# A change to a kernel

A Trainium2 kernel in raw Bass. Each change is traced through the code before it is run; then its result is given, and at the end why.

## The inputs

From the reference program:

~~~python
D_MODEL = 1024
BATCH = 1
SEQ = 1024
DEPTH = 1
DEC_BATCH = 1
DEC_SEQ = 256
PAST_LEN = 128
HEAD_DIM = 64
N_HEADS = 8
N_KV_HEADS = 2
GQ = N_HEADS // N_KV_HEADS
Q_DIM = N_HEADS * HEAD_DIM
KV_DIM = N_KV_HEADS * HEAD_DIM
WINDOW = 128
BLK = 128
N_BUCKETS = 32
MAX_DISTANCE = 128
D_INNER = 1024
SSD_HEAD_DIM = 64
N_SSD_HEADS = D_INNER // SSD_HEAD_DIM
N_SSD_GROUPS = 2
HPG = N_SSD_HEADS // N_SSD_GROUPS
D_STATE = 64
CHUNK = 128
CONV_WIDTH = 5
CONV_PAD = CONV_WIDTH // 2
BC_DIM = N_SSD_GROUPS * D_STATE
CONV_DIM = D_INNER + 2 * BC_DIM
N_EGROUPS = 4
EXPERTS_PER_GROUP = 4
N_EXPERTS = N_EGROUPS * EXPERTS_PER_GROUP
TOP_K_INNER = 2
D_EXPERT = 256
PLE_DIM = 256
EPS = 1e-6
SPLIT_SIZES = [Q_DIM, KV_DIM, KV_DIM, D_INNER, CONV_DIM, N_SSD_HEADS, N_SSD_HEADS, D_MODEL, D_MODEL]
IN_COLS = int(sum(SPLIT_SIZES))
SPLITS = [int(s) for s in np.cumsum(SPLIT_SIZES)[:-1]]
kernel_name = "hybrid_swa_ssd_hmoe_encoder"
~~~

The reference program's inputs, by name, type and shape:

~~~text
x_prompt: float32 [1, 1024, 1024]
x_sample: float32 [1, 256, 1024]
p_prompt: float32 [1, 1, 1024, 256]
p_sample: float32 [1, 1, 256, 256]
g_mix: float32 [1, 1024]
w_in: float32 [1, 1024, 5152]
rel_bias: float32 [32, 8]
attn_sink: float32 [1, 8]
w_attn_out: float32 [1, 512, 1024]
conv_w: float32 [1, 5, 1280]
conv_b: float32 [1, 1280]
a_log_f: float32 [1, 16]
a_log_b: float32 [1, 16]
dt_bias_f: float32 [1, 16]
dt_bias_b: float32 [1, 16]
d_skip: float32 [1, 16]
ssd_norm_g: float32 [1, 1024]
w_ssd_out: float32 [1, 1024, 1024]
w_out: float32 [1, 1024, 1024]
g_ffn: float32 [1, 1024]
router_g: float32 [1, 1024, 4]
router_g_b: float32 [1, 4]
router_e: float32 [1, 1024, 16]
router_e_b: float32 [1, 16]
w_gate_up: float32 [1, 16, 1024, 512]
w_down: float32 [1, 16, 256, 1024]
g_ple: float32 [1, 1024]
w_ple_gate: float32 [1, 1024, 1024]
w_ple_proj: float32 [1, 256, 1024]
g_final: float32 [1024]
~~~

## The kernel

This version passes the check below. Parts that the changes do not touch are left out, as marked.

~~~python
from contextlib import ExitStack
import numpy as np
import concourse.bass as bass
from concourse import mybir
F32 = mybir.dt.float32
F32R = mybir.dt.float32r
I32 = mybir.dt.int32
U32 = mybir.dt.uint32
ALU = mybir.AluOpType
ACT = mybir.ActivationFunctionType
AX = mybir.AxisListType
ds = bass.ds
P = 128
# ... lines 14 to 39 left out
U_XBC = 0
U_REST = U_XBC + 10
EARLY = 2
# ... lines 43 to 86 left out
    def sems(self, ctx, *names):
        made = [self.nc.alloc_semaphore(n) for n in names]
        self.used.extend(made)
        return made
# ... lines 91 to 97 left out
O_W = O_KEEP + 4256
# ... lines 99 to 103 left out
def weight_ring(k, tag):
    raw = k.at(f"wraw_{tag}", [P, 2, 1024], F32, O_W)
    hi = k.at(f"whi_{tag}", [P, 2, 1024], F32R, O_W + 2 * 4096)
    lo = k.at(f"wlo_{tag}", [P, 2, 1024], F32R, O_W + 4 * 4096)
    return raw, hi, lo
def split_pair(k, tag, ktiles=KT, offset=O_R1):
    hi = k.at(f"hi_{tag}", [P, ktiles, T], F32R, offset)
    lo = k.at(f"lo_{tag}", [P, ktiles, T], F32R, offset + ktiles * T * 4)
# ... lines 112 to 114 left out
def warm_up(pe, k, bank, count):
    ident = k.const[:, C_ID:C_ID + P]
    for _ in range(count):
        pe.matmul(bank.rearrange("p (a n) -> p a n", a=4), ident, ident.unsqueeze(1).to_broadcast([P, 4, P]),
                  start=True, stop=True)
class ResidentUnits:
    def __init__(self, k, tag, base, more, n_units=8, offset=O_W, slots=None, early=None):
        self.k, self.base, self.n, self.early = k, base, n_units, early
        at = slots or [offset + 4096 * j for j in range(12)] + list(more)
        self.raw = [k.at(f"{tag}_raw{n}", [P, 1024], F32, at[2 * n]) for n in range(n_units)]
        self.lo = [k.at(f"{tag}_lo{n}", [P, 1024], F32R, at[2 * n]) for n in range(n_units)]
        self.hi = [k.at(f"{tag}_hi{n}", [P, 1024], F32R, at[2 * n + 1]) for n in range(n_units)]
        self.w_in = k.sems(None, *(f"{tag}_w_in{n}" for n in range(n_units)))
        names = ("w_lo_even", "w_lo_odd") if early is None else ("w_lo_early", "w_lo_late")
        self.w_hi, *self.w_lo = k.sems(None, f"{tag}_w_hi", *(f"{tag}_{n}" for n in names))
# ... lines 130 to 134 left out
    def load_unit(self, sp, n):
        sp.dma_start(self.raw[n][:, :], self.k.d["units"][self.base + n]).then_inc(self.w_in[n], 16)
    def load(self, sp):
        for n in range(self.n):
            self.load_unit(sp, n)
    def split_hi(self, act, n):
        act.wait_ge(self.w_in[n], 16)
        act.activation(self.hi[n][:, :], self.raw[n][:, :], ACT.Copy).then_inc(self.w_hi, 1)
    def split_lo(self, eng, n):
        eng.wait_ge(self.w_hi, n + 1)
# ... lines 145 to 152 left out
        block = ctx.enter_context(nc.Block())
# ... lines 154 to 157 left out
class TileNorm:
# ... lines 159 to 165 left out
    def load(self, sp):
        sp.dma_start(self.gb[:, :], self.gain.partition_broadcast(P)).then_inc(self.g_in, 16)
# ... lines 168 to 184 left out
def pe_channel_tile(pe, out, whi, wlo, hi, lo, ktiles):
    cols = [(0, 512), (512, 512), (1024, 256)]
    for kk in range(ktiles):
        for w, h in ((whi, hi), (whi, lo), (wlo, hi)):
            for n, (c, size) in enumerate(cols):
# ... lines 190 to 198 stand in the diff
        xc = k.at("conv_out", [P, 2, T], F32, O_R2 + 4 * PADDED * 4)
# ... lines 200 to 207 stand in the diff
            "xbc_turned", "xbc_tok")
        cw_in, pads = k.sems(ctx, "cw_in", "xbc_pads")
        stored = k.sems(ctx, "xbc_stored0", "xbc_stored1")
        ch_stored, early_copied, early_stored = k.sems(ctx, "xbc_ch_stored", "early_copied", "early_stored")
        ident = k.const[:, C_ID:C_ID + P]
# ... lines 213 to 219 stand in the diff
            sp.sem_inc(stored[0], 16)
            sp.sem_inc(stored[1], 16)
            xtok = d["xtok"].rearrange("(t p) c -> p t c", p=P)
            def load(c, s):
                sp.wait_ge(w_lo, c + 1)
                sp.dma_start(raw[:, s, :], d["units"][ds(U_XBC + c, 1), :, :].rearrange("u p n -> (u p) n")
                             ).then_inc(w_in[s], 16)
# ... lines 227 to 233 stand in the diff
                    load(2 * i + s + 4, s)
                    store(2 * i + s, s)
            load(10, 0)
            load(11, 1)
            for c in (6, 7, 8):
                store(c, c % 2)
            load(12, 0)
            load(13, 1)
            store(9, 1)
# ... lines 243 to 254 stand in the diff
                act.activation(whi[:, s, :], raw[:, s, :], ACT.Copy).then_inc(w_hi, 1)
            def pad(c, s):
                act.wait_ge(mm_done, c + 3)
                act.wait_ge(conv_read, c + 1)
                act.activation(xpad[:, s, 2:2 + SEQS[0]].rearrange("p (a n) -> p a n", a=2), gp[s][:, 0:2, :], ACT.Copy)
                act.activation(xpad[:, s, SEQ2_AT + 2:SEQ2_AT + 2 + SEQS[1]], gp[s][:, 2, 0:SEQS[1]],
                               ACT.Copy).then_inc(padded, 1)
            def silu(c, s):
                act.wait_ge(conv_read, c + 3)
# ... lines 264 to 271 stand in the diff
                    pad(2 * i + s, s)
                    split(2 * i + s + 2, s, i + 2)
                    silu(2 * i + s, s)
            for s in range(2):
                pad(8 + s, s)
                split(10 + s, s, 6)
                silu(8 + s, s)
            act.wait_ge(silu_done, 12)
            act.dma_start(d["bc"].rearrange("(s p) t -> p s t", p=P), xc[:, :, :]).then_inc(ch_stored, 16)
            for n in range(EARLY):
                act.wait_ge(mm_done, 10 + n + 3)
# ... lines 283 to 297 stand in the diff
                pe.wait_ge(w_lo, c + 3)
                pe.wait_ge(padded, c + 1)
                if not first:
                    pe.wait_ge(tok_copied, 3 * c - 2)
                w = whi[:, s, :].rearrange("p (k c) -> p k c", k=KT)
                wl = wlo[:, s, :].rearrange("p (k c) -> p k c", k=KT)
                pe_channel_tile(pe, gp[s], w, wl, hi, lo, KT).then_inc(mm_done, 1)
            def turn(c, s):
                pe.wait_ge(silu_done, c + 3)
                for n, (a, m) in enumerate(GROUPS):
                    if n:
                        pe.wait_ge(tok_copied, 3 * c + n + 1)
                    for j in range(m):
                        mm = pe.transpose(turned_into(s, n)[:, j, :], xc[:, s, (a + j) * P:(a + j + 1) * P], ident)
# ... lines 312 to 319 stand in the diff
                product(2 * i + 2, 0)
                turn(2 * i + 1, 1)
# ... lines 322 to 327 left out
        def _(dve):
            dve.sem_inc(padded, 2)
            dve.sem_inc(conv_read, 2)
# ... lines 331 to 336 stand in the diff
                dve.tensor_scalar(cv[:, s, :], xpad[:, s, 0:CONV_LEN], cw[:, ds(c, 1), 0:1], cw[:, ds(c, 1), CONV:CONV + 1],
                                  ALU.mult, ALU.add).then_inc(conv_step, 1)
# ... lines 339 to 343 left out
            def tokens(c, s, i):
                dve.wait_ge(stored[s], 16 * (i + 1))
                for n, (a, m) in enumerate(GROUPS):
                    dve.wait_ge(turned, 3 * c + n + 7)
                    dve.tensor_copy(xt[:, s, a:a + m, :], turned_into(s, n)[:, 0:m, :]).then_inc(tok_copied, 1)
            conv(0, 0)
            with dve.Fori(0, 4) as i:
                tokens(2 * i, 0, i)
                conv(2 * i + 1, 1)
                tokens(2 * i + 1, 1, i)
                conv(2 * i + 2, 0)
# ... lines 355 to 360 stand in the diff
        self.dt = k.at("ssd_dt", [P, NT, 32], F32, o)
        self.dta = k.at("ssd_dta", [P, NT, 32], F32, o + 1280)
        self.minus = k.at("ssd_minus_dta", [P, NT, 32], F32, o + 2560)
        self.ln_dt = k.at("ssd_ln_dt", [P, NT, 32], F32, o + 3840)
        self.e0 = k.at("ssd_e0", [P, 2, NT, N_SSD], F32, o + 5120)
        self.tot = k.at("ssd_tot", [P, NT, 32], F32, o + 6400)
        self.cf = k.at("ssd_cf", [P, 2, NT, N_SSD], F32, o + 7680)
        self.et = k.at("ssd_et", [P, States.STEPS, N_SSD], F32, o + 8960)
# ... lines 369 to 440 left out
        c, bank = slice(t0 * P, (t0 + m) * P), self.sums[n % 2]
# ... lines 442 to 459 left out
        for bank, at, mask, rhs in ((0, 0, C_GT, f), (0, 160, C_LT, b), (1, 0, C_ONE, q.dta[:, :, :])):
# ... lines 461 to 483 left out
class States:
# ... lines 485 to 501 left out
    def load(self, sp, s):
        if s >= 2:
            sp.wait_ge(self.mm, s - 1)
        for n in range(2):
            t = self.chunk(n, s)
            sp.dma_start(self.x[n][s % 2][:, :], self.k.d["xtok"][t * P:(t + 1) * P, 0:D + P]).then_inc(self.x_in[n][s % 2], 16)
# ... lines 508 to 551 left out
class BiasTables:
    def __init__(self, k, banks, banks_free, offset, o_slid):
# ... lines 554 to 558 left out
        (self.ones_set, self.tab_in, self.line_done, self.line_copied, self.line_stored, self.slid_in, self.flipped,
         self.copied, self.firsts) = k.sems(None, *(f"bias_{n}" for n in (
# ... lines 561 to 575 left out
    def tensor_flip(self, pe):
        pe.wait_ge(self.slid_in, 16)
        for h in range(N_HEADS):
            if h >= 2:
                pe.wait_ge(self.copied, h - 1)
# ... lines 581 to 584 left out
    def vector(self, dve, done):
# ... lines 586 to 588 left out
        for h in range(N_HEADS):
            dve.wait_ge(self.flipped, h + 1)
            dve.tensor_copy(bias[:, 0, h, :], self.bp[h % 2][:, 0:BAND]).then_inc(self.copied, 1)
        dve.wait_ge(self.copied, N_HEADS)
        dve.sem_inc(done, 1)
        for v in (1, 2):
            dve.tensor_copy(bias[:, v, :, :], bias[:, 0, :, :]).then_inc(self.firsts, 1)
# ... lines 596 to 617 stand in the diff
            sp.sem_inc(stored[1], 16)
            def load(c, s):
                sp.wait_ge(w_lo, c + 1)
                sp.dma_start(raw[:, s, :], d["units"][ds(U_REST + EARLY + c, 1), :, :].rearrange("u p n -> (u p) n")
                             ).then_inc(w_in[s], 16)
            def store(c, s):
                sp.wait_ge(copied, c + 3)
# ... lines 625 to 632 stand in the diff
                if c + 4 < n_tiles:
                    load(c + 4, c % 2)
                if c == FIRST - 2:
                    sp.wait_ge(states.free, 1)
                    sp.wait_ge(decays.rows_stored, 96)
                    states.load(sp, 0)
                    states.load(sp, 1)
                if FIRST <= c < FIRST + states.STEPS - 2:
                    states.load(sp, c - FIRST + 2)
                store(c, c % 2)
            for s in range(2):
                sp.wait_ge(stored[s], 16 * (n_tiles // 2 + 1))
        @block.scalar
        def _(act):
            act.sem_inc(copied, 2)
            act.preload_act_table_set("natural_log_exp_and_others")
            def split(c, s, n):
                act.wait_ge(w_in[s], 16 * n)
                act.wait_ge(mm_done, c + 1)
                act.activation(whi[:, s, :], raw[:, s, :], ACT.Copy).then_inc(w_hi, 1)
            def copy(c, s, n):
                act.wait_ge(mm_done, c + 3)
                act.wait_ge(stored[s], 16 * n)
                act.activation(got[:, s, 0:1024].rearrange("p (a n) -> p a n", a=2), gp[s][:, 0:2, :], ACT.Copy)
# ... lines 657 to 662 stand in the diff
            for c in range(1, n_tiles):
                copy(c, c % 2, c // 2 + 1)
                if c + 2 < n_tiles:
                    split(c + 2, c % 2, c // 2 + 2)
# ... lines 667 to 670 left out
                    decays.scalar_rows(act, 2)
                    decays.store_rows(act)
# ... lines 673 to 678 stand in the diff
            pool.sem_inc(w_lo, 4)
            def rest(c, s):
                pool.wait_ge(w_hi, c + 1)
# ... lines 682 to 695 stand in the diff
                states.carry(dve, s)
                if s + 1 < states.STEPS:
                    states.scale(dve, s + 1)
        @block.tensor
# ... lines 700 to 710 stand in the diff
            decays.tensor_rows(pe, 1)
            product(2, 0)
# ... lines 713 to 720 left out
            for c in range(8, n_tiles):
# ... lines 722 to 724 left out
def pe_token_tile(pe, out, hi, lo, t, w, c, ktiles=KT):
    for kk in range(ktiles):
        n, half = c * (ktiles // 2) + kk // 2, slice((kk % 2) * 512, (kk % 2) * 512 + 512)
        if t == 0 and kk % 2 == 0:
            w.wait_unit(pe, n)
        pe.matmul(out, hi[:, kk, :], w.hi[n][:, half], start=(kk == 0), stop=False)
# ... lines 731 to 741 stand in the diff
        xn = [k.at(f"z_xn{s}", [P, D], F32, O_R2 + (8 + s) * 4096) for s in range(2)]
        norm = TileNorm(k, "zn", d["g_mix"], O_R2 + 10 * 4096, O_KEEP + 3008)
# ... lines 744 to 748 left out
        banks = ctx.enter_context(nc.psum_tensor("z_banks", [P, 3, 512], F32))
        tp = banks[:, 0:2, :].rearrange("p a (b n) -> p (a b) n", n=P)
        dp = ctx.enter_context(nc.psum_tensor("dt_p", [P, NT, 32], F32))
# ... lines 752 to 762 stand in the diff
                if t >= 2:
                    sp.wait_ge(norm.normed, t - 1)
                sp.dma_start(xin[t % 2][:, :], d["x"][t * P:(t + 1) * P, :]).then_inc(x_in[t % 2], 16)
            def store(n):
                g, c = TILES[n]
                t0, m = GROUPS[g]
                sp.wait_ge(silued, n + 1)
                sp.dma_start(d["zch"][t0:t0 + m, :, c * P:(c + 1) * P].rearrange("t p i -> p t i"),
                             zt[:, n % 4, 0:m * P].rearrange("p (t i) -> p t i", t=m)).then_inc(stored[n % 4], 16)
            load(0)
            load(1)
            norm.load(sp)
            w.load(sp)
            sp.dma_start(wd_raw[:, :, :], d["w_dt"]).then_inc(wd_in, 16)
            load(2)
            load(3)
            for n in range(len(TILES)):
# ... lines 780 to 785 stand in the diff
        def _(act):
            def square(t):
# ... lines 788 to 793 left out
            def split(t):
                act.wait_ge(turned, t + 1)
                act.activation(of_tile(hi, t), tp, ACT.Copy).then_inc(hi_s, 1)
            def silu(n):
                size = GROUPS[TILES[n][0]][1] * P
                act.wait_ge(tile_done, n + 1)
                if n >= 4:
                    act.wait_ge(stored[n % 4], 16 * (n // 4))
                act.activation(zt[:, n % 4, 0:size], zp[n % 4][:, 0:size], ACT.Silu).then_inc(silued, 1)
            act.preload_act_table(ACT.Silu)
            square(0)
            square(1)
            split(0)
            for n in range(4):
                w.split_hi(act, n)
            split(1)
            square(2)
            for n in range(4, 8):
                w.split_hi(act, n)
            square(3)
# ... lines 814 to 819 stand in the diff
                    square(TURNS[at] + 2)
                if n == 20:
                    act.wait_ge(dt_done, 1)
                    act.activation(dt_ch[:, 0:SEQS[0]].rearrange("p (a n) -> p a n", a=2), banks[0:32, 0:2, :], ACT.Copy)
                    act.activation(dt_ch[:, SEQS[0]:T], banks[0:32, 2, 0:SEQS[1]], ACT.Copy).then_inc(dt_copied, 1)
# ... lines 825 to 837 left out
        def _(pe):
            def turn(t):
                pe.wait_ge(norm.normed, t + 1)
                if t:
                    pe.wait_ge(lo_s, t)
                for c in range(KT):
                    mm = pe.transpose(tp[:, c, :], xn[t % 2][:, c * P:(c + 1) * P], ident)
                mm.then_inc(turned, 1)
            def product(n):
                g, ct = TILES[n]
                t0, m = GROUPS[g]
                pe.wait_ge(lo_s, t0 + m)
                if n >= 4:
                    pe.wait_ge(silued, n - 3)
# ... lines 852 to 860 left out
                mm.then_inc(tile_done, 1)
# ... lines 862 to 864 left out
            for n, at in enumerate(TILES):
# ... lines 866 to 868 left out
                if n == 19:
                    pe.wait_ge(lo_s, NT)
                    pe.wait_ge(wd_l, 1)
                    pe_channel_tile(pe, banks[0:32], wd_hi, wd_lo, hi, lo, KT).then_inc(dt_done, 1)
            pe.wait_ge(dt_copied, 1)
            for n in range(NT):
                mm = pe.transpose(dp[:, n, :], dt_ch[:, n * P:(n + 1) * P], k.const[0:32, C_ID:C_ID + 32])
            mm.then_inc(dt_turned, 1)
        @block.vector
        def _(dve):
            def normed(t):
# ... lines 880 to 882 left out
                if t >= 2:
                    dve.wait_ge(turned, t - 1)
                norm.apply(dve, t, xin[t % 2][:, :], xn[t % 2][:, :])
            def rest(t):
                dve.wait_ge(hi_s, t + 1)
                dve.tensor_tensor(of_tile(lo, t), tp, of_tile(hi, t).bitcast(F32), ALU.subtract).then_inc(lo_s, 1)
            normed(0)
            normed(1)
            rest(0)
            w.split_lo(dve, 0)
            w.split_lo(dve, 2)
            rest(1)
# ... lines 895 to 897 left out
            dve.wait_ge(wd_h, 1)
            dve.tensor_tensor(wd_lo[:, :, :], wd_raw[:, :, :], wd_hi[:, :, :].bitcast(F32), ALU.subtract).then_inc(wd_l, 1)
            normed(3)
            for t in range(2, NT):
# ... lines 902 to 908 stand in the diff
    with ExitStack() as ctx:
        o = O_R1 + 10 * 4096
# ... lines 911 to 920 left out
        sp_ = ctx.enter_context(nc.psum_tensor("score_p", [P, 4, 512], F32))
        tp = [ctx.enter_context(nc.psum_tensor(f"att_tp{s}", [P, 512], F32)) for s in range(2)]
        pv_bank = ctx.enter_context(nc.psum_tensor("pv_p", [P, 512], F32))
        pv = pv_bank[:, 0:4 * (HEAD + 1)].rearrange("p (i e) -> p i e", i=4)
        ap_ = ctx.enter_context(nc.psum_tensor("att_t", [P, 4, P], F32))
        qk_in = k.sems(ctx, "qk_in0", "qk_in1")
        names = ("v_in", "v_zero", "v_turned", "v_copied", "sink_in", "sink_neg", "score_done", "scored", "step",
                 "probs", "turned", "pt_ready", "pv_done", "att_done", "att_turned", "att_hi_s",
                 "att_lo_s", "ready", "pv_step", "ones_set", "sunk")
        (v_in, v_zero, v_turned, v_copied, sink_in, sink_neg, score_done, scored, step, probs,
         turned, pt_ready, pv_done, att_done, att_turned, att_hi_s, att_lo_s, ready, pv_step, ones_set, sunk) = k.sems(
# ... lines 932 to 939 left out
        next_raw, next_hi, next_lo = ring
        next_in, next_split = k.sems(ctx, "att_next_in", "att_next_split")
        block = ctx.enter_context(nc.Block())
        @block.sync
        def _(sp):
            sp.wait_ge(v_zero, 2)
            for n in range(NT):
# ... lines 947 to 955 left out
                if n == 1:
                    for u in range(2):
                        sp.dma_start(next_raw[:, u, :], d["units"][U_AO + u]).then_inc(next_in, 16)
# ... lines 959 to 970 left out
        def _(pe):
# ... lines 972 to 982 left out
            def turn(u, i):
# ... lines 984 to 989 left out
                mm.then_inc(turned, 1)
# ... lines 991 to 1027 left out
        def _(act):
            act.dma_start(vt[:, :], d["rest"][5 * P:6 * P, :]).then_inc(v_in, 16)
# ... lines 1030 to 1036 left out
            def copy(u, i):
                j = 4 * u + i
                act.wait_ge(turned, j + 1)
                if j >= 4:
                    act.wait_ge(pv_done, j - 3)
                act.activation(pt[:, j % 4, :], tp[j % 2][:, 0:BAND], ACT.Copy).then_inc(pt_ready, 1)
            def split(n):
                act.wait_ge(att_turned, n + 1)
                act.activation(att_hi[:, :, n * P:(n + 1) * P], ap_[:, :, :], ACT.Copy).then_inc(att_hi_s, 1)
# ... lines 1046 to 1056 left out
        def _(dve):
# ... lines 1058 to 1060 left out
            def stats(u):
                b, h = u % 3, u % 2
                dve.wait_ge(score_done, u + 1)
                if u >= 3:
                    dve.wait_ge(turned, 4 * (u - 2))
# ... lines 1066 to 1089 left out
            def rest(n):
                dve.wait_ge(att_hi_s, n + 1)
                dve.tensor_tensor(att_lo[:, :, n * P:(n + 1) * P], ap_[:, :, :], att_hi[:, :, n * P:(n + 1) * P].bitcast(F32),
                                  ALU.subtract).then_inc(att_lo_s, 1)
# ... lines 1094 to 1110 left out
def stage_out_att(k, ctx, block, hi, lo, ring, early):
    nc, d = k.nc, k.d
    UNITS = KT // 2
    raw, whi, wlo = ring
    gate = [k.at(f"ao_gate{s}", [P, T], F32, O_ST + s * 5120) for s in range(2)]
    prod = [k.at(f"ao_prod{s}", [P, T], F32, O_R1 + 10 * 4096 + s * 5120) for s in range(2)]
    gp = [ctx.enter_context(nc.psum_tensor(f"ao_p{s}", [P, 3, 512], F32)) for s in range(2)]
    w_in = k.sems(ctx, "ao_w_in0", "ao_w_in1")
    g_in = k.sems(ctx, "ao_g_in0", "ao_g_in1")
    stored = k.sems(ctx, "ao_stored0", "ao_stored1")
    w_hi, w_lo, mm_done, sig, used = k.sems(ctx, *(f"ao_{n}" for n in ("w_hi", "w_lo", "mm", "sig", "used")))
    @block.sync
    def _(sp):
        def load_gate(c):
            if c >= 2:
                sp.wait_ge(used, c - 1)
            sp.dma_start(gate[c % 2][:, :], d["rest"][(6 + c) * P:(7 + c) * P, :]).then_inc(g_in[c % 2], 16)
# ... lines 1128 to 1177 left out
def stage_out_ssd(k, ctx, block, hi, lo, mixed, ring, y_lo_done, next_split, out_w):
    nc, d = k.nc, k.d
    TOKENS = ((0, 512, 8), (512, 512, 16), (1024, 256, 20))
    if True:
        raw, whi, wlo = ring
# ... lines 1183 to 1185 left out
        gp = [ctx.enter_context(nc.psum_tensor(f"so_p{s}", [P, 3, 512], F32)) for s in range(2)]
        w_in = k.sems(ctx, f"so_w_in0", f"so_w_in1")
        g_in = k.sems(ctx, f"so_g_in0", f"so_g_in1")
        w_hi, w_lo, mm_done, sig, used, prod_done, range_done, mixed_last = k.sems(
# ... lines 1190 to 1285 left out
def stage_ssd_scan(k, ctx, block, y_hi, y_lo, ring, out_att):
    nc, d = k.nc, k.d
    UNITS = 2 * NT
    if True:
# ... lines 1290 to 1475 left out
        def _(act):
# ... lines 1477 to 1499 left out
            def split(w):
                t, g = w // 2, w % 2
                act.wait_ge(normed, w + 1)
                act.activation(y_hi[:, 4 * g:4 * g + 4, t * P:(t + 1) * P], v[:, :, :], ACT.Copy).then_inc(hi_done, 1)
# ... lines 1504 to 1525 left out
        def _(dve):
# ... lines 1527 to 1560 left out
            def rest(w):
                t, g = w // 2, w % 2
                dve.wait_ge(hi_done, w + 1)
                if w == 0:
                    for n in range(2):
                        dve.wait_ge(ao_stored[n], 16 * (KT // 2))
                here = slice(t * P, (t + 1) * P)
                dve.tensor_tensor(y_lo[:, 4 * g:4 * g + 4, here], v[:, :, :], y_hi[:, 4 * g:4 * g + 4, here].bitcast(F32),
                                  ALU.subtract).then_inc(lo_done, 1)
# ... lines 1570 to 1596 left out
        self.ring = k.at("block_ring", [P, NBLK], I32, O_KEEP + 160)
        self.past = k.at("blocks_past", [P, N_EXP], I32, O_KEEP + 320)
        self.token = k.at("slot_token", [P, NBLK], I32, O_KEEP + 384)
class ExpertWeights:
    def __init__(self, k, r):
        self.k, self.r = k, r
        self.raw = [k.at(f"ex_raw{s}", [P, 6, 1024], F32, O_W + 6 * 4096 * s) for s in range(2)]
        self.lo = k.at("ex_wlo", [P, 2, 6, 1024], F32R, O_W)
        self.hi = k.at("ex_whi", [P, 2, 6, 1024], F32R, O_W + 12 * 4096)
        self.w_in = [k.sems(None, *(f"ex_w_in{s}{n}" for n in range(6))) for s in range(2)]
        self.w_hi = k.sems(None, *(f"ex_w_hi{n}" for n in range(6)))
        self.w_lo = k.sems(None, *(f"ex_w_lo{n}" for n in range(6)))
# ... lines 1609 to 1633 left out
    def load(self, sp, e, n):
        at = (e * 6 + n) * P
        w = self.k.d["experts"][at:at + P, :] if e < N_EXP else self.k.d["units"][U_PG + n]
        sp.dma_start(self.raw[e % 2][:, n, :], w).then_inc(self.w_in[e % 2][n], 16)
# ... lines 1638 to 1651 left out
def out_units(k):
    st = [O_ST + 5120 * j for j in range(4)]
    raw = [O_W + 9 * 4096, O_W + 11 * 4096, O_W, O_W + 4096, st[0], st[2], st[1], st[3]]
    hi = [O_W + 10 * 4096, O_ST + 5 * 4096] + [O_W + j * 4096 for j in (2, 4, 3, 5, 6, 7)]
    return ResidentUnits(k, "out", U_OUT, [], slots=[x for pair in zip(raw, hi) for x in pair], early=4)
def stage_out_route(k, ctx, block, mixed, hi, lo, x1, r, w, y_lo_done, gated, range_done, mixed_last, last_range):
    nc, d = k.nc, k.d
    if True:
# ... lines 1660 to 1671 left out
        tile_done, added, m_hi, m_lo, par_in, stored, turned, copied, routed = k.sems(
# ... lines 1673 to 1800 left out
def stage_route(k, ctx, block, r, ew):
    nc, d = k.nc, k.d
    if True:
# ... lines 1804 to 1813 left out
        a1, a2, both, off, w16 = (tile(n, [P, NT, N_EXP]) for n in ("a1", "a2", "both", "off", "w16"))
# ... lines 1815 to 1837 left out
        ew.tx = ctx.enter_context(nc.psum_tensor("ex_tx", [P, KT, P], F32))
# ... lines 1839 to 1841 left out
        p_in0, p_in1, p_turned, hi_s, lo_s, pp_done, pp_copied = k.sems(
# ... lines 1843 to 2036 left out
def stage_experts(k, ctx, block, r, ew, gu, banks, token_set, pp_done, pp_stored):
    nc, d = k.nc, k.d
    if True:
        raw, whi, wlo = ew.raw, ew.hi, ew.lo
# ... lines 2041 to 2052 left out
        w_lo, w_used = ew.w_lo, ew.w_used
        stored = k.sems(ctx, "ex_stored0", "ex_stored1")
# ... lines 2055 to 2113 left out
        def _(pe):
# ... lines 2115 to 2119 left out
            def gate_up(b, s):
                need, ring = ring_of(b)
# ... lines 2122 to 2132 left out
            def down(b, s):
                need, ring = ring_of(b)
# ... lines 2135 to 2167 left out
        def _(act):
# ... lines 2169 to 2172 left out
            def gate(b, s):
                act.wait_ge(w_used[3], b + 3)
                act.activation(act_t[s][:, :], gu[s][:, 0:F], ACT.Silu)
                act.activation(up[s][:, :], gu[s][:, F:2 * F], ACT.Copy).then_inc(up_copied, 1)
            def y_copy(b, s):
                act.wait_ge(w_used[5], b + 3)
                act.wait_ge(stored[s], 8 * (b - s) + 16)
                act.activation(ys[s][:, :], yp[:, :], ACT.Copy).then_inc(y_copied, 1)
            def a_split(b, s):
                act.wait_ge(a_turned, b + 1)
                act.activation(ah[s][:, :, :], ta[:, :, :], ACT.Copy)
                act.activation(asr[s][:, :, :], ta[:, :, :], ACT.Copy).then_inc(a_hi, 1)
            def store(b, s):
                act.wait_ge(y_copied, b + 2)
                act.dma_start(d["y_slots"][ds(b * P, P), :], ys[s][:, :]).then_inc(stored[s], 16)
# ... lines 2188 to 2199 left out
            act.wait_ge(stored[0], 8 * (NBLK + 1) + 16)
            act.wait_ge(stored[1], 8 * (NBLK - 1) + 16)
class GateUnits:
    def __init__(self, k, ew):
        self.k = k
        self.lo = [ew.lo[:, 0, n, :] for n in range(6)] + [k.at(f"pg_lo{n}", [P, 1024], F32R, O_W + n * 4096) for n in (6, 7)]
        self.hi = [ew.hi[:, 0, n, :] for n in range(6)] + [k.at(f"pg_hi{n}", [P, 1024], F32R, O_W + (n + 2) * 4096) for n in (6, 7)]
        self.raw = {n: k.at(f"pg_raw{n}", [P, 1024], F32, O_W + n * 4096) for n in (6, 7)}
        self.w_in = k.sems(None, "pg_w_in6", "pg_w_in7")
        self.w_hi, self.w_lo = k.sems(None, "pg_w_hi", "pg_w_lo")
    def load(self, sp):
        for n in (6, 7):
            sp.dma_start(self.raw[n][:, :], self.k.d["units"][U_PG + n]).then_inc(self.w_in[n - 6], 16)
    def split_hi(self, act, n):
        act.wait_ge(self.w_in[n - 6], 16)
        act.activation(self.hi[n][:, :], self.raw[n][:, :], ACT.Copy).then_inc(self.w_hi, 1)
    def split_lo(self, eng, n):
        eng.wait_ge(self.w_hi, n - 5)
        eng.tensor_tensor(self.lo[n][:, :], self.raw[n][:, :], self.hi[n][:, :].bitcast(F32), ALU.subtract).then_inc(self.w_lo, 1)
    def wait_unit(self, pe, n):
        if n >= 6:
            pe.wait_ge(self.w_lo, n - 5)
def stage_output(k, r, x, ew):
    nc, d = k.nc, k.d
    with ExitStack() as ctx:
        at = [O_W + (18 + t) * 4096 for t in range(14)] + [O_W + n * 4096 for n in (10, 11)] + [O_ST + n * 4096 for n in range(4)]
        hi, lo = ([k.at(f"g_{n}{t}", [P, KT, P], F32R, at[h * NT + t]) for t in range(NT)] for h, n in enumerate(("hi", "lo")))
# ... lines 2227 to 2236 left out
        combined, part, turned, hi_s, lo_s = k.sems(ctx, *(f"cm_{n}" for n in ("combined", "part", "turned", "hi", "lo")))
        tile_done, sig, gated, added, stored = k.sems(ctx, "pg_tile", "pg_sig", "pg_gated", "pg_added", "pg_stored")
        ident = k.const[:, C_ID:C_ID + P]
        block = ctx.enter_context(nc.Block())
        @block.sync
        def _(sp):
            def store(t):
                out = d["y_prompt"][0, t * P:(t + 1) * P, :] if t < QB else d["y_sample"][0, (t - QB) * P:(t - QB + 1) * P, :]
                sp.wait_ge(final.normed, t + 1)
                sp.dma_start(out, first[t][:, :]).then_inc(stored, 16)
# ... lines 2247 to 2251 left out
            for t in range(NT):
                sp.wait_ge(tile_done, t + 1)
# ... lines 2254 to 2263 left out
            sp.wait_ge(stored, 16 * NT)
# ... lines 2265 to 2288 left out
        def _(act):
            act.preload_act_table(ACT.Sigmoid)
            def square(t):
                act.wait_ge(combined, t + 1)
                if t >= 2:
                    act.wait_ge(turned, t - 1)
                norm.square(act, t, x[:, t, :], xn[t % 2][:, :])
            def split(t):
                act.wait_ge(turned, t + 1)
                act.activation(hi[t][:, :, :], tp[t % 2][:, :, :], ACT.Copy).then_inc(hi_s, 1)
# ... lines 2299 to 2303 left out
            for t in range(NT + 1):
                if t + 1 < NT:
                    split(t + 1)
                if t:
                    act.wait_ge(tile_done, t)
# ... lines 2309 to 2315 left out
        def _(pe):
            def turn(t):
                pe.wait_ge(norm.normed, t + 1)
                if t >= 2:
                    pe.wait_ge(lo_s, t - 1)
                for c in range(KT):
                    mm = pe.transpose(tp[t % 2][:, c, :], xn[t % 2][:, c * P:(c + 1) * P], ident)
                mm.then_inc(turned, 1)
            warm_up(pe, k, zp[0][:, 0:512], 6)
            turn(0)
            for t in range(NT):
                if t + 1 < NT:
                    turn(t + 1)
                pe.wait_ge(lo_s, t + 1)
# ... lines 2330 to 2333 left out
                mm.then_inc(tile_done, 1)
        @block.vector
        def _(dve):
# ... lines 2337 to 2344 left out
            def rest(t):
                dve.wait_ge(hi_s, t + 1)
                dve.tensor_tensor(lo[t][:, :, :], tp[t % 2][:, :, :], hi[t][:, :, :].bitcast(F32), ALU.subtract
                                  ).then_inc(lo_s, 1)
# ... lines 2349 to 2363 left out
            rest(0)
            w.split_lo(dve, 7)
            for t in range(NT + 1):
                if t + 1 < NT:
                    rest(t + 1)
# ... lines 2369 to 2378 left out
def build(nc, dram, upto=99):
    scratch = {
        "bc": ([2 * P, T], F32), "xtok": ([T, D + 256], F32), "rest": ([22 * P, T], F32),
# ... lines 2382 to 2388 left out
    k = Core(nc, dram)
    k.dt_raw = k.at("dt_raw", [P, NT, 32], F32, O_KEEP + 256)
# ... lines 2391 to 2401 stand in the diff
    y_hi, y_lo = split_pair(k, "y")
    mixed = k.at("mixed", [P, KT, T], F32, O_R2)
    so_ring = weight_ring(k, "so")
    with k.nc.Block() as block:
        with ExitStack() as ctx:
            def out_att(early):
                with ExitStack() as inner:
                    return stage_out_att(k, inner, block, att_hi, att_lo, ring, early)
            done = stage_ssd_scan(k, ctx, block, y_hi, y_lo, so_ring, out_att)
        out_w = out_units(k)
        with ExitStack() as ctx:
            last = stage_out_ssd(k, ctx, block, y_hi, y_lo, mixed, so_ring, *done, out_w)
# ... lines 2414 to 2416 left out
        with ExitStack() as ctx:
            stage_out_route(k, ctx, block, mixed, m_hi, m_lo, x1, r, out_w, done[0], *last)
    k.clear_semaphores()
    ew = ExpertWeights(k, r)
    with ExitStack() as ctx:
        with k.nc.Block() as block:
            gu, *rest = stage_route(k, ctx, block, r, ew)
            stage_experts(k, ctx, block, r, ew, gu, *rest)
    k.clear_semaphores()
    stage_output(k, r, x1, ew)
def _units(w_in, w_attn_out, w_ssd_out, w_out, w_ple_gate, w_ple_proj):
# ... lines 2428 to 2433 left out
    q, kk, v, z, xbc, dt, ga, gs = np.split(w_in, np.cumsum([512, 128, 128, 1024, 1280, 32, 1024]), axis=1)
    q = q.reshape(D, N_KV, GQ, HEAD).transpose(0, 2, 1, 3).reshape(D, N_HEADS * HEAD)
    ao = by_channel(w_attn_out).reshape(4, 2, P, 512).transpose(0, 2, 1, 3).reshape(4, P, 1024)
    units = [by_channel(xbc), by_channel(q), by_channel(kk), by_channel(v), by_channel(ga), by_channel(gs),
             by_token(z), ao, by_channel(w_ssd_out), by_token(w_out), by_token(w_ple_gate), by_token(w_ple_proj)]
    return np.ascontiguousarray(np.concatenate(units)), dt.reshape(KT, P, 32).transpose(1, 0, 2)
def kernel(**inputs):
# ... lines 2441 to 2444 left out
    units, w_dt = _units(a["w_in"][0], a["w_attn_out"][0], a["w_ssd_out"][0], a["w_out"][0], a["w_ple_gate"][0],
# ... lines 2446 to 2470 left out
~~~

## The check

Each version is built for the chip and then run in the instruction-level simulator with its race detector on. The run must end, and the outputs must be finite and agree with the reference within bounds. A version can fail by a data race, a semaphore race, a deadlock, NaN or inf, wrong values, a read of memory that it has not written, or a refusal by the build. The simulator fills memory that was never written with NaN and refuses most reads of bytes that still belong to an earlier tile.

## Change 1, to the kernel above

~~~diff
--- before.py
+++ after.py
@@ -190,9 +190,9 @@
                 mm = pe.matmul(out[:, n, 0:size], w[:, kk, :], h[:, kk, c:c + size],
                                start=(kk == 0 and w is whi and h is hi), stop=(kk == ktiles - 1 and w is wlo))
     return mm
-def stage_project_conv(k, hi, lo, ring):
+def stage_project_conv(k, ctx, block, hi, lo, ring, project_z):
     nc, d = k.nc, k.d
-    with ExitStack() as ctx:
+    if True:
         raw, whi, wlo = ring
         xpad = k.at("xpad", [P, 2, PADDED], F32, O_R2)
         cv = k.at("conv_acc", [P, 2, CONV_LEN], F32, O_R2 + 2 * PADDED * 4)
@@ -200,8 +200,6 @@
         xt = k.at("conv_tok", [P, 2, NT, P], F32, O_R2 + 6 * PADDED * 4)
         got = k.at("early_out", [P, EARLY, T], F32, O_ST)
         cw = k.at("conv_w", [P, 10, CONV + 1], F32, O_KEEP)
-        gp = [ctx.enter_context(nc.psum_tensor(f"xbc_p{s}", [P, 3, 512], F32)) for s in range(2)]
-        tb = [ctx.enter_context(nc.psum_tensor(f"xbc_t{s}", [P, 4, P], F32)) for s in range(2)]
         w_in = k.sems(ctx, "xbc_w_in0", "xbc_w_in1")
         w_hi, w_lo, mm_done, padded, conv_step, conv_read, silu_done, turned, tok_copied = k.sems(
             ctx, "xbc_w_hi", "xbc_w_lo", "xbc_mm", "xbc_padded", "xbc_conv_step", "xbc_conv_read", "xbc_silu",
@@ -213,7 +211,16 @@
         GROUPS = [(8, 2), (0, 4), (4, 4)]
         def turned_into(s, n):
             return gp[s][:, 2, SEQS[1]:512].rearrange("p (a n) -> p a n", n=P) if n == 0 else tb[n - 1][:, :, :]
-        block = ctx.enter_context(nc.Block())
+        def load_first(sp):
+            for n in range(2):
+                sp.dma_start(raw[:, n, :], d["units"][U_XBC + n]).then_inc(w_in[n], 16)
+        def split_first(act):
+            for n in range(2):
+                act.wait_ge(w_in[n], 16)
+                act.activation(whi[:, n, :], raw[:, n, :], ACT.Copy).then_inc(w_hi, 1)
+        z_tile, z_silued, z_stored, dt_kept = project_z(load_first, split_first)
+        gp = [ctx.enter_context(nc.psum_tensor(f"xbc_p{s}", [P, 3, 512], F32)) for s in range(2)]
+        tb = [ctx.enter_context(nc.psum_tensor(f"xbc_t{s}", [P, 4, P], F32)) for s in range(2)]
         @block.sync
         def _(sp):
             sp.dma_start(cw[:, :, :], d["conv"]).then_inc(cw_in, 16)
@@ -227,7 +234,7 @@
             def store(c, s):
                 sp.wait_ge(tok_copied, 3 * c + 6)
                 sp.dma_start(xtok[:, :, ds(c * P, P)], xt[:, s, :, :]).then_inc(stored[s], 16)
-            for c in range(4):
+            for c in (2, 3):
                 load(c, c % 2)
             with sp.Fori(0, 3) as i:
                 for s in range(2):
@@ -243,12 +250,8 @@
             for n in range(EARLY):
                 sp.wait_ge(early_copied, n + 1)
                 sp.dma_start(d["rest"][n * P:(n + 1) * P, :], got[:, n, :]).then_inc(early_stored, 16)
-            sp.wait_ge(stored[0], 96)
-            sp.wait_ge(stored[1], 96)
-            sp.wait_ge(early_stored, 16 * EARLY)
         @block.scalar
         def _(act):
-            act.preload_act_table(ACT.Silu)
             def split(c, s, n):
                 act.wait_ge(w_in[s], 16 * n)
                 act.wait_ge(mm_done, c + 1)
@@ -264,8 +267,6 @@
                 act.wait_ge(turned, 3 * c + 1)
                 act.activation(xc[:, s, 0:SEQS[0]], cv[:, s, 0:SEQS[0]], ACT.Silu)
                 act.activation(xc[:, s, SEQS[0]:T], cv[:, s, SEQ2_AT:SEQ2_AT + SEQS[1]], ACT.Silu).then_inc(silu_done, 1)
-            split(0, 0, 1)
-            split(1, 1, 1)
             act.wait_ge(pads, 1)
             with act.Fori(0, 4) as i:
                 for s in range(2):
@@ -283,15 +284,19 @@
                 act.activation(got[:, n, 0:1024].rearrange("p (a n) -> p a n", a=2), gp[n % 2][:, 0:2, :], ACT.Copy)
                 act.activation(got[:, n, 1024:T], gp[n % 2][:, 2, 0:256], ACT.Copy).then_inc(early_copied, 1)
                 split(12 + n, n, 7)
-            act.wait_ge(ch_stored, 16)
         @block.gpsimd
         def _(pool):
+            pool.sem_inc(w_lo, 2)
+            def rest(c, s):
+                pool.wait_ge(w_hi, c + 1)
+                pool.tensor_tensor(wlo[:, s, :], raw[:, s, :], whi[:, s, :].bitcast(F32), ALU.subtract).then_inc(w_lo, 1)
+            rest(0, 0)
+            rest(1, 1)
+            pool.wait_ge(z_tile, 24)
             pool.memset(xpad[:, :, :], 0.0).then_inc(pads, 1)
-            pool.sem_inc(w_lo, 2)
-            with pool.Fori(0, (12 + EARLY) // 2) as i:
+            with pool.Fori(1, (12 + EARLY) // 2) as i:
                 for s in range(2):
-                    pool.wait_ge(w_hi, 2 * i + s + 1)
-                    pool.tensor_tensor(wlo[:, s, :], raw[:, s, :], whi[:, s, :].bitcast(F32), ALU.subtract).then_inc(w_lo, 1)
+                    rest(2 * i + s, s)
         @block.tensor
         def _(pe):
             def product(c, s, first=False):
@@ -312,8 +317,9 @@
                     mm.then_inc(turned, 1)
             pe.sem_inc(mm_done, 2)
             pe.sem_inc(turned, 6)
-            warm_up(pe, k, gp[0][:, 0, :], 4)
             product(0, 0, first=True)
+            pe.wait_ge(z_silued, 24)
+            pe.wait_ge(dt_kept, 1)
             with pe.Fori(0, 4) as i:
                 product(2 * i + 1, 1)
                 turn(2 * i, 0)
@@ -331,6 +337,8 @@
             dve.sem_inc(silu_done, 2)
             dve.sem_inc(tok_copied, 3)
             dve.wait_ge(cw_in, 16)
+            for s in range(4):
+                dve.wait_ge(z_stored[s], 96)
             def conv(c, s):
                 dve.wait_ge(padded, c + 3)
                 dve.wait_ge(silu_done, c + 1)
@@ -355,6 +363,7 @@
             tokens(8, 0, 4)
             conv(9, 1)
             tokens(9, 1, 4)
+    return stored, ch_stored, early_copied, early_stored, w_lo, tok_copied
 class SsdTiles:
     def __init__(self, k):
         o = O_SSD
@@ -596,22 +605,21 @@
         dve.wait_ge(self.firsts, 2)
         dve.memset(bias[:, 1, :, 0:P], NEG)
         dve.memset(bias[:, 2, :, 2 * P:], NEG)
-def stage_project_rest(k, hi, lo, q, ring):
+def stage_project_rest(k, ctx, block, hi, lo, q, ring, xt_stored, ch_stored, early_copied, early_stored, first_lo, tok_copied):
     nc, d = k.nc, k.d
     n_tiles = 22 - EARLY
-    with ExitStack() as ctx:
+    if True:
         raw, whi, wlo = ring
         got = k.at("rest_out", [P, 2, T], F32, O_ST)
+        gp = [ctx.enter_context(nc.psum_tensor(f"rest_p{s}", [P, 3, 512], F32)) for s in range(2)]
         spare = [ctx.enter_context(nc.psum_tensor(f"rest_spare{n}", [P, 512], F32)) for n in range(2)]
         decays = Decays(k, q, spare, O_ST + 10240)
         tables = BiasTables(k, spare, decays.rows_read, O_ST + 20736, O_W + 6 * 4096)
         states = States(k, q, spare, O_ST + 10240)
         FIRST = 9
-        gp = [ctx.enter_context(nc.psum_tensor(f"rest_p{s}", [P, 3, 512], F32)) for s in range(2)]
         w_in = k.sems(ctx, "rest_w_in0", "rest_w_in1")
         stored = k.sems(ctx, "rest_stored0", "rest_stored1")
         w_hi, w_lo, mm_done, copied = k.sems(ctx, "rest_w_hi", "rest_w_lo", "rest_mm", "rest_copied")
-        block = ctx.enter_context(nc.Block())
         @block.sync
         def _(sp):
             sp.sem_inc(stored[0], 16)
@@ -625,8 +633,9 @@
                 sp.dma_start(d["rest"][ds((c + EARLY) * P, P), :], got[:, s, :]).then_inc(stored[s], 16)
             for s in range(2):
                 sp.sem_inc(w_in[s], 16)
-            load(2, 0)
-            load(3, 1)
+            for s in range(2):
+                sp.wait_ge(first_lo, 2 + 12 + s + 1)
+                load(2 + s, s)
             decays.sync(sp)
             tables.sync_tables(sp)
             for c in range(n_tiles):
@@ -657,6 +666,7 @@
                 act.activation(got[:, s, 1024:T], gp[s][:, 2, 0:256], ACT.Copy).then_inc(copied, 1)
             act.sem_inc(w_hi, 2)
             decays.scalar_first(act)
+            act.wait_ge(early_stored, 16 * EARLY)
             copy(0, 0, 1)
             split(2, 0, 2)
             decays.scalar_sums(act)
@@ -673,6 +683,7 @@
                 if FIRST < c <= FIRST + states.STEPS:
                     states.store(act, c - FIRST - 1)
             states.wait_stored(act)
+            act.wait_ge(ch_stored, 16)
             act.wait_ge(decays.rows_stored, 96)
         @block.gpsimd
         def _(pool):
@@ -682,14 +693,19 @@
                 pool.tensor_tensor(wlo[:, s, :], raw[:, s, :], whi[:, s, :].bitcast(F32), ALU.subtract).then_inc(w_lo, 1)
             rest(2, 0)
             rest(3, 1)
+            rest(4, 0)
             tables.pool_line(pool)
-            with pool.Fori(2, n_tiles // 2) as i:
+            rest(5, 1)
+            with pool.Fori(3, n_tiles // 2) as i:
                 for s in range(2):
                     rest(2 * i + s, s)
         @block.vector
         def _(dve):
             tables.vector_ones(dve)
             decays.vector(dve)
+            dve.wait_ge(ch_stored, 16)
+            for s in range(2):
+                dve.wait_ge(xt_stored[s], 96)
             tables.vector(dve, states.free)
             states.scale(dve, 0)
             for s in range(states.STEPS):
@@ -700,11 +716,16 @@
         def _(pe):
             pe.sem_inc(mm_done, 2)
             def product(c, s):
-                pe.wait_ge(w_lo, c + 3)
-                pe.wait_ge(copied, c + 1)
+                if c < 2:
+                    pe.wait_ge(first_lo, 2 + 12 + c + 1)
+                    pe.wait_ge(early_copied, c + 1)
+                else:
+                    pe.wait_ge(w_lo, c + 3)
+                    pe.wait_ge(copied, c + 1)
                 pe_channel_tile(pe, gp[s], whi[:, s, :].rearrange("p (k c) -> p k c", k=KT),
                                 wlo[:, s, :].rearrange("p (k c) -> p k c", k=KT), hi, lo, KT).then_inc(mm_done, 1)
             product(0, 0)
+            pe.wait_ge(tok_copied, 33)
             decays.tensor(pe)
             product(1, 1)
             decays.tensor_rows(pe, 0)
@@ -731,11 +752,11 @@
         pe.matmul(out, hi[:, kk, :], w.lo[n][:, half], start=False, stop=False)
         mm = pe.matmul(out, lo[:, kk, :], w.hi[n][:, half], start=False, stop=(kk == ktiles - 1))
     return mm
-def stage_norm_project_z(k, hi, lo):
+def stage_norm_project_z(k, ctx, block, hi, lo, load_next, split_next):
     nc, d = k.nc, k.d
     GROUPS = ((0, 2), (2, 4), (6, 4))
     TURNS = {(0, c): 2 + c // 2 for c in (0, 2, 4, 6)} | {(1, c): 6 + c // 2 for c in (0, 2, 4, 6)}
-    with ExitStack() as ctx:
+    if True:
         w = ResidentUnits(k, "z", U_Z, [O_R2 + 4096 * j for j in range(4)])
         zt = k.at("z_out", [P, 4, 512], F32, O_R2 + 4 * 4096)
         xin = [k.at(f"z_x{s}", [P, D], F32, O_R2 + (6 + s) * 4096) for s in range(2)]
@@ -752,11 +773,10 @@
         zp = [ctx.enter_context(nc.psum_tensor(f"z_p{b}", [P, 512], F32)) for b in range(4)]
         stored = k.sems(ctx, *(f"z_stored{s}" for s in range(4)))
         x_in = k.sems(ctx, "z_x_in0", "z_x_in1")
-        tile_done, silued, wd_in, wd_h, wd_l, dt_done, dt_copied, dt_turned, turned, hi_s, lo_s = k.sems(
-            ctx, "z_tile", "z_silu", "wd_in", "wd_h", "wd_l", "dt_done", "dt_copied", "dt_turned", "z_turned", "z_hi", "z_lo")
+        tile_done, silued, wd_in, wd_h, wd_l, dt_done, dt_copied, dt_turned, dt_kept, turned, hi_s, lo_s = k.sems(
+            ctx, "z_tile", "z_silu", "wd_in", "wd_h", "wd_l", "dt_done", "dt_copied", "dt_turned", "dt_kept", "z_turned", "z_hi", "z_lo")
         ident = k.const[:, C_ID:C_ID + P]
         TILES = [(g, c) for g in range(3) for c in range(KT)]
-        block = ctx.enter_context(nc.Block())
         @block.sync
         def _(sp):
             def load(t):
@@ -780,6 +800,9 @@
                 store(n)
                 if n % 2 == 0 and 4 + n // 2 < NT:
                     load(4 + n // 2)
+                if n == 19:
+                    sp.wait_ge(tile_done, 20)
+                    load_next(sp)
             for s in range(4):
                 sp.wait_ge(stored[s], 16 * (len(TILES) // 4))
         @block.scalar
@@ -814,6 +837,9 @@
             act.wait_ge(wd_in, 16)
             act.activation(wd_hi[:, :, :], wd_raw[:, :, :], ACT.Copy).then_inc(wd_h, 1)
             for n, at in enumerate(TILES):
+                if n == 20:
+                    act.wait_ge(tile_done, 20)
+                    split_next(act)
                 silu(n)
                 if at in TURNS:
                     split(TURNS[at])
@@ -902,7 +928,8 @@
                 rest(t)
                 normed(t + 2)
             dve.wait_ge(dt_turned, 1)
-            dve.tensor_copy(k.dt_raw[:, :, :], dp[:, :, :])
+            dve.tensor_copy(k.dt_raw[:, :, :], dp[:, :, :]).then_inc(dt_kept, 1)
+    return tile_done, silued, stored, dt_kept
 def stage_attention(k, att_hi, att_lo, ring):
     nc, d = k.nc, k.d
     UNITS = 2 * NT
@@ -2391,11 +2418,16 @@
     k.bias = k.at("bias", [P, 3, N_HEADS, BAND], F32, O_R2)
     stage_load_constants(k)
     hi, lo = split_pair(k, "h")
-    stage_norm_project_z(k, hi, lo)
     ring = weight_ring(k, "in")
-    stage_project_conv(k, hi, lo, ring)
-    q = SsdTiles(k)
-    stage_project_rest(k, hi, lo, q, ring)
+    with k.nc.Block() as block:
+        def project_z(load_next, split_next):
+            with ExitStack() as inner:
+                return stage_norm_project_z(k, inner, block, hi, lo, load_next, split_next)
+        with ExitStack() as ctx:
+            done = stage_project_conv(k, ctx, block, hi, lo, ring, project_z)
+        q = SsdTiles(k)
+        with ExitStack() as ctx:
+            stage_project_rest(k, ctx, block, hi, lo, q, ring, *done)
     att_hi, att_lo = split_pair(k, "att", 4)
     stage_attention(k, att_hi, att_lo, ring)
     k.clear_semaphores()
~~~

### Trace

1. Hunks in order.
- Conv signature takes `ctx, block, project_z`; `gp`/`tb` allocation moves below a new call to `project_z`; `load_first`/`split_first` fill `raw` and `whi` for units 0 and 1.
- Conv SP loads `(2, 3)` only and loses its final waits. Conv Act loses the Silu preload, two splits and the `ch_stored` wait. Pool splits 0 and 1 early, then waits `z_tile` 24 before the `xpad` memset, then loops from 1.
- PE loses `warm_up`, gains waits on `z_silued` and `dt_kept` after product 0. DVE gains waits on `z_stored`.
- Rest takes conv's semaphores, allocates `gp` before `spare`, and gains waits on `first_lo`, `early_stored`, `early_copied`, `tok_copied`, `ch_stored`, `xt_stored`. Pool runs `rest(4, 0)` before `pool_line` and `rest(5, 1)` after it.
- z calls `load_next` and `split_next`, adds `dt_kept`. `build` puts three stages in one block.

2. Does the early load hit live z weights? The ring occupies O_W slots 0-1 (raw), 2-3 (whi), 4-5 (wlo). z units 0, 1, 2 occupy slots 0-1, 2-3, 4-5. By the indexing in `pe_token_tile`, channel tiles 0-3 use units 0-3 and tiles 4-7 use units 4-7; z's own product lines are left out. TILES 16-19 are then the last users of units 0-3. SP waits `tile_done` 20 and Act waits the same before writing `whi`. Pool writes `wlo` after `w_hi`, which follows Act's wait. PE matmuls complete in program order, so 20 covers all earlier tiles.

3. Can that load stall z? SP at n=19 has passed `store(19)`, which needs `silued` 20; Act gave it before reaching n=20. Act then waits `tile_done` 20 and `w_in` 16. PE tile 23 needs `silued` 20, already there. SP's later stores need `silued` 21 and on, after `split_next`. The chain has no cycle.

4. Conv counters. Pool: `w_lo` 2, then 3 and 4 after `rest(0)`, `rest(1)`. `load(2)` waits 3, `load(3)` waits 4: raw slots read. `split(2, 0, 2)` waits `w_in[0]` 32 = 16 + 16. The loop from 1 to 6 covers 2..13, so `w_lo` ends at 16 and `split(13)` needs 112 = 7 loads. Counts agree.

5. PSUM at the z/conv edge. z holds 3 + 1 + 4 banks. With allocation in order, conv `gp[0]` lands on `z_banks`, `gp[1]` on `dp`, `zp0`, `zp1`, and `tb` on `zp2`, `zp3`. Product 0 writes `gp[0]` before the new waits: is `z_banks` still read? Its readers are the split/rest of every token tile, closed by `pe.wait_ge(lo_s, NT)`, and Act's `dt_ch` copies, closed by `pe.wait_ge(dt_copied, 1)`. Both stand earlier in PE's stream. Product 1 and the turns come after `z_silued` 24 and `dt_kept` 1, which free `zp` and `dp`. Product 0's wait on `padded` 1 needs DVE's `sem_inc`, reached after `dt_turned`, which PE has already issued.

6. SBUF at O_R2. With PADDED about 1288, `xpad` covers 0..10304, `cv` to 20576, `xc` 20608..30848, `xt` 30912..41152. z units 6 and 7 lie at 0..16384, `zt` at 16384..24576, `xin` to 32768, `xn` to 40960, gain after.
- `xpad` memset: units 6 and 7 end with `z_tile` 24.
- `cv`: `padded` 3 follows `mm_done` 3, after all z matmuls; the `zt` part needs the z stores, closed by `dve.wait_ge(z_stored[s], 96)` (six stores each).
- `xc`: Act waits `conv_read`, after those DVE waits.
- `xt`: DVE waits `turned` from PE, whose z transposes precede.
The places of `dt_ch` and the `wd` tiles are left out.

7. Rest loads and products. `first_lo` is conv's `w_lo`: 15 means split 12 done, 16 means split 13. Load 2 overwrites `raw[0]` after 15; its other wait, `w_lo` 3, is met by Pool's 4. Product 0 reads `whi[0]`, `wlo[0]` after 15, product 1 after 16. `split(2)` needs `w_in` 32 = 16 + 16 and `mm_done` 3, product 0 done. Product 2 needs `w_lo` 5 and `copied` 3, as produced.

8. PSUM at the conv/rest edge. Rest `gp[0]`, `gp[1]` take conv's six banks, `spare` takes `tb`. Early copy n reads `gp[n]`, closed by `early_copied` c+1. The turned corner of bank 2 is read by DVE: product 10 waited `tok_copied` 28 (tile 8's first group), product 11 waited 31. `spare` follows `tok_copied` 33 = 3 + 30, all copies.

9. Other buffers and the DRAM. `rest_out` overlays `early_out`: Act waits `early_stored` 32 before `copy(0)`. `bias` over O_R2 is written by DVE after `ch_stored` 16 and `xt_stored` 96 = 16 + 5·16. `states.load` reads `xtok`; SP waits `states.free`, raised by `tables.vector` after those same DVE waits. `dt_raw`: Act passes `mm_done` 4 for pad 1, and PE issued product 1 after `dt_kept`. The removed waits on the stores thus reappear before the block ends.

10. Does `rest(4, 0)` before `pool_line` close a loop? It needs `split(4)`, hence `copy(2)`, product 2 and `load(4)`. Product 2 precedes any flip after it on PE. SP issues `load(4)` after `tables.sync_tables(sp)`. Should that method wait for the line, a deadlock would follow; its body is left out. Its name and place fit a plain load of tables, but nothing printed settles it.

11. Tables and semaphores. The Silu set is already preloaded by z, and Copy and the square stay legal beside it. One semaphore is added. Several engine functions on one block already occur in `stage_out_att`. O_SSD's value is left out.

12. Forecast: the printed lines show no fault. The riskiest new access is product 0 into `gp[0]` over `z_banks`, closed by `pe.wait_ge(dt_copied, 1)`. The remaining doubt is step 10, and the unseen offsets. The version should pass.

Verdict before the run: it passes the check (chance of passing: 75 in 100).

### Result

The version passed the check. It also gave the right result on a Trainium2 chip.

## Why change 1 passed

A near version failed with a data race:

~~~text
PsumBankConflict: PSUM bank conflict (core 0): PE WRITE(xbc_p1) and the earlier DVE READ(dt_p) both use PSUM bank 3, partitions 0-31, and nothing orders them: the earlier instruction is DVE instruction #36 and engine PE is only synchronized with DVE instructions through #35.
Prior Instruction I-1281 : DVE TensorCopy wait:S[dt_turned]>=1 out=[dt.float32@dt_raw_50_set:[[320, 128], [1, 320]]] in=[dt.float32@dt_p_set:[[320, 128], [1, 320]]] 
[cut]
~~~

From that version to this one:

~~~diff
--- before.py
+++ after.py
@@ -219,5 +219,5 @@
                 act.wait_ge(w_in[n], 16)
                 act.activation(whi[:, n, :], raw[:, n, :], ACT.Copy).then_inc(w_hi, 1)
-        z_tile, z_silued, z_stored = project_z(load_first, split_first)
+        z_tile, z_silued, z_stored, dt_kept = project_z(load_first, split_first)
         gp = [ctx.enter_context(nc.psum_tensor(f"xbc_p{s}", [P, 3, 512], F32)) for s in range(2)]
         tb = [ctx.enter_context(nc.psum_tensor(f"xbc_t{s}", [P, 4, P], F32)) for s in range(2)]
@@ -320,4 +320,5 @@
             product(0, 0, first=True)
             pe.wait_ge(z_silued, 24)
+            pe.wait_ge(dt_kept, 1)
             with pe.Fori(0, 4) as i:
                 product(2 * i + 1, 1)
@@ -633,6 +634,7 @@
             for s in range(2):
                 sp.sem_inc(w_in[s], 16)
-            load(2, 0)
-            load(3, 1)
+            for s in range(2):
+                sp.wait_ge(first_lo, 2 + 12 + s + 1)
+                load(2 + s, s)
             decays.sync(sp)
             tables.sync_tables(sp)
@@ -772,6 +774,6 @@
         stored = k.sems(ctx, *(f"z_stored{s}" for s in range(4)))
         x_in = k.sems(ctx, "z_x_in0", "z_x_in1")
-        tile_done, silued, wd_in, wd_h, wd_l, dt_done, dt_copied, dt_turned, turned, hi_s, lo_s = k.sems(
-            ctx, "z_tile", "z_silu", "wd_in", "wd_h", "wd_l", "dt_done", "dt_copied", "dt_turned", "z_turned", "z_hi", "z_lo")
+        tile_done, silued, wd_in, wd_h, wd_l, dt_done, dt_copied, dt_turned, dt_kept, turned, hi_s, lo_s = k.sems(
+            ctx, "z_tile", "z_silu", "wd_in", "wd_h", "wd_l", "dt_done", "dt_copied", "dt_turned", "dt_kept", "z_turned", "z_hi", "z_lo")
         ident = k.const[:, C_ID:C_ID + P]
         TILES = [(g, c) for g in range(3) for c in range(KT)]
@@ -927,6 +929,6 @@
                 normed(t + 2)
             dve.wait_ge(dt_turned, 1)
-            dve.tensor_copy(k.dt_raw[:, :, :], dp[:, :, :])
-    return tile_done, silued, stored
+            dve.tensor_copy(k.dt_raw[:, :, :], dp[:, :, :]).then_inc(dt_kept, 1)
+    return tile_done, silued, stored, dt_kept
 def stage_attention(k, att_hi, att_lo, ring):
     nc, d = k.nc, k.d
~~~

The riskiest place is PSUM at the seam between the z stage and the conv stage. With the three stages in one block, conv's `gp` and `tb` take banks that z has just released by name only; nothing but semaphores separates the users. The message places `xbc_p1` and `dt_p` in the same bank, 3. z's last reader of `dt_p` is the DVE copy into `k.dt_raw`; conv's first writer of `xbc_p1` is `product(1, 1)` on PE.

PE's own order covers its transposes into `dt_p`, but not DVE's later read. `pe.wait_ge(z_silued, 24)` orders Act's reads of `zp`, not that DVE read. This version adds `.then_inc(dt_kept, 1)` to the copy and `pe.wait_ge(dt_kept, 1)` before the loop that holds `product(2 * i + 1, 1)`.

The near version lacked both: its copy carried no increment, and the simulator found PE synchronized with DVE only through #35 while the copy was #36. The diff also adds the `first_lo` waits before the rest stage's first loads; the message does not concern them. The deciding rule, that accesses to one bank and quadrant by two engines must be ordered, is in the Trainium skill's PSUM page and in the message.

`product(0, 0, first=True)` may run earlier, because `pe.wait_ge(lo_s, NT)` and `pe.wait_ge(dt_copied, 1)`, which close DVE's and Act's reads of `z_banks`, already precede it on PE.

The trace in hindsight. The forecast was right. Step 5 decided it: it placed conv's `gp[1]` on `dp` and closed it with `dt_kept`, the pair in the near version's message. In step 6, "z units 6 and 7 lie at 0..16384" agrees with `[O_R2 + 4096 * j for j in range(4)]`. The counts in steps 4, 7 and 9 (16, 112, 15 and 16, 32, 96) recount correctly. Step 10 left open whether `tables.sync_tables` waits on Pool's line; the pass rules out a deadlock there in the simulator, and the chip run ended with the right result too. Steps 2, 6, 10 and 11 rested partly on left-out lines: z's product loop, the places of `dt_ch` and `wd`, the table method, the value of O_SSD.

To carry over. When stages that had separate blocks are merged into one, list for each reused PSUM bank the last reader on every engine, and find the wait by which the new writer's engine learns of that read.
